# A change to a kernel

A Trainium2 kernel in Tile for eight cores. Each change is traced through the code before it is run; then its result is given, and at the end why.

## The inputs

From the reference program:

~~~python
D_MODEL = 1024
BATCH = 1
SEQ = 256
DEPTH = 2
CHUNK = 64
HEAD_DIM = 64
A_HEADS = 8
A_WIDTH = A_HEADS * HEAD_DIM
A_LEFT_CHUNKS = 8
A_BAND = (A_LEFT_CHUNKS + 1) * CHUNK
REL_CLIP = 256
POOL_WINDOWS = (2, 4, 8, 16)
POOL_GROUPS = 4
POOL_GROUP_DIM = 128
B_WIDTH = POOL_GROUPS * POOL_GROUP_DIM
C_HEADS = 4
C_QK_WIDTH = C_HEADS * 2 * HEAD_DIM
C_V_DIM = 2 * HEAD_DIM
C_WIDTH = C_HEADS * C_V_DIM
Q_BLOCK = 128
ROPE_THETA = 500000.0
ROPE_DIM = HEAD_DIM // 4
N_BRANCH = 3
IN_SIZES = [A_WIDTH] * 3 + [B_WIDTH] + [C_QK_WIDTH] * 2 + [C_WIDTH] + [D_MODEL] * N_BRANCH
D_IN = sum(IN_SIZES)
N_EXPERTS = 64
TOP_K = 8
N_GROUPS = 8
TOPK_GROUPS = 4
EXPERT_DIM = 256
ROUTED_SCALE = 2.5
DISPATCH_BLOCK = 128
DN_ALPHA = (2 * DEPTH) ** 0.25
DN_BETA = (8 * DEPTH) ** -0.25
LN_EPS = 1e-5
RMS_EPS = 1e-5
kernel_name = "hybrid_chunk_causal_moe_trunk"
_drawn_inputs = setup_float32
def setup_float32(seed: int = 0) -> dict:
    key = jax.random.key(0)
    ks = jax.random.split(key, 24)
    L, D, E, F = DEPTH, D_MODEL, N_EXPERTS, EXPERT_DIM
    def nrm(k, shape, scale):
        return jax.random.normal(k, shape, jnp.float32) * scale
    return {
        "x": nrm(ks[0], (BATCH, SEQ, D), 1.0),
        "w_in": nrm(ks[1], (L, D, D_IN), D ** -0.5),
        "rel_bias": nrm(ks[2], (L, A_HEADS, 2 * REL_CLIP + 1), 0.2),
        "pool_w": nrm(ks[3], (L, POOL_GROUPS, POOL_GROUP_DIM, POOL_GROUP_DIM), POOL_GROUP_DIM ** -0.5),
        "pool_scale": 1.0 + nrm(ks[4], (L, B_WIDTH), 0.05),
        "lambda_q1": nrm(ks[5], (L, HEAD_DIM), 0.1),
        "lambda_k1": nrm(ks[6], (L, HEAD_DIM), 0.1),
        "lambda_q2": nrm(ks[7], (L, HEAD_DIM), 0.1),
        "lambda_k2": nrm(ks[8], (L, HEAD_DIM), 0.1),
        "subln_g": 1.0 + nrm(ks[9], (L, C_V_DIM), 0.05),
        "w_branch_a": nrm(ks[10], (L, A_WIDTH, D), A_WIDTH ** -0.5),
        "w_branch_b": nrm(ks[11], (L, B_WIDTH, D), B_WIDTH ** -0.5),
        "w_branch_c": nrm(ks[12], (L, C_WIDTH, D), C_WIDTH ** -0.5),
        "w_out": nrm(ks[13], (L, D, D), D ** -0.5 * DN_BETA),
        "ln1_g": 1.0 + nrm(ks[14], (L, D), 0.05),
        "ln1_b": nrm(ks[15], (L, D), 0.02),
        "router_w": nrm(ks[16], (L, D, E), D ** -0.5),
        "router_bias": nrm(ks[17], (L, E), 0.01),
        "expert_w_gate_up": nrm(ks[18], (L, E, D, 2 * F), D ** -0.5),
        "expert_w_down": nrm(ks[19], (L, E, F, D), F ** -0.5 * DN_BETA),
        "shared_w_gate_up": nrm(ks[20], (L, D, 2 * F), D ** -0.5),
        "shared_w_down": nrm(ks[21], (L, F, D), F ** -0.5 * DN_BETA),
        "ln2_g": 1.0 + nrm(ks[22], (L, D), 0.05),
        "ln2_b": nrm(ks[23], (L, D), 0.02),
    }
def setup_float32(seed=0):
    import zlib
    import numpy as np
    out = dict(_drawn_inputs(seed))
    spreads = {}
    factors = {}
    for name, (base, spread) in spreads.items():
        noise = np.random.default_rng([zlib.crc32(name.encode()), seed]).standard_normal(out[name].shape)
        drawn = base * np.exp(spread * noise) if base else spread * noise
        out[name] = __import__('jax').numpy.asarray(drawn.astype(out[name].dtype))
    for name, factor in factors.items():
        out[name] = (out[name] * factor).astype(out[name].dtype)
    return out
def setup_inputs():
    return {k: jnp.asarray(v).astype(jnp.bfloat16) for k, v in setup_float32(0).items()}
~~~

## The kernel

This version passes the check below. Parts that the changes do not touch are left out, as marked.

~~~python
import numpy as np
import concourse.bass as bass
from concourse import mybir
BF = mybir.dt.bfloat16
F16 = mybir.dt.float16
F32 = mybir.dt.float32
ALU = mybir.AluOpType
ACT = mybir.ActivationFunctionType
AX = mybir.AxisListType
ALL = ("core_a", "core_b", "hbm")
GROUPS = [list(range(8))]
CAP = 4.9
ALPHA = 4 ** 0.25
NEG = -60000.0
def input_shard_spec():
    return {
        "rel_bias": (None, ("core_b", "hbm"), None),
        "pool_w": (None, ("core_a", "core_b"), None, None),
        "pool_scale": (None, ("core_a", "core_b")),
        "w_branch_a": (None, None, ALL),
        "w_branch_b": (None, None, ALL),
        "w_branch_c": (None, None, ALL),
        "expert_w_gate_up": (None, ALL, None, None),
        "expert_w_down": (None, ALL, None, None),
        "shared_w_down": (None, ALL, None),
    }
# ... lines 27 to 73 left out
def kernel(tc, ins, outs):
    import contextlib
    with contextlib.ExitStack() as st:
        st.enter_context(tc.manual_schedule())
        _Kernel(tc, ins, outs, st).run()
class _Kernel:
    def __init__(self, tc, ins, outs, st):
        self.tc, self.ins, self.outs, self.nc = tc, ins, outs, tc.nc
        self.pool = st.enter_context(tc.sbuf_pool(name="sb", bufs=1))
        self.wp = st.enter_context(tc.sbuf_pool(name="wp", bufs=1))
        self.ep = st.enter_context(tc.sbuf_pool(name="ep", bufs=8))
        self.wk = st.enter_context(tc.sbuf_pool(name="wk", bufs=1))
        self.psum = st.enter_context(tc.psum_pool(name="ps", bufs=8))
        self.hist = []
        self.gate = None
        self.turn = 0
    def bank(self, name, dt=F32):
        return self.psum.tile([128, 512 if dt == F32 else 1024], dt, tag="b", name=name)
    def after(self, inst, prev, why):
        self.tc.add_manual_dep(inst, prev.name, mybir.DependencyInfo(mybir.DependencyClass.Sync, mybir.DependencyReason.DATA), reason=why)
# ... lines 94 to 110 left out
    def load_wz(self, l, depth, between=None):
        wz = self.wp.tile([128, 8, 896], BF, name="wz", tag="wz")
# ... lines 113 to 115 left out
        def part(cols):
            for base, off, o in cols:
                self.load(wz[:, :, o:o + 128], src[:, :, bass.ds(off + base, 128)], depth)
# ... lines 119 to 123 left out
    def load_bias(self, l, G, depth):
        for h in range(2):
            rb = self.ins["rel_bias"][l, h]
            for i in range(2):
                self.load(G[:, h, i, :], bass.AP(tensor=rb.tensor, offset=rb.offset + 1 + 128 * i, ap=[[1, 128], [1, 256]]), depth)
    def load_mixer_a(self, l, depth, G=None):
        wp, ins, load = self.wp, self.ins, self.load
        d = {}
        if G is None:
            G = wp.tile([128, 2, 2, 256], BF, name="G", tag="G")
            self.load_bias(l, G, depth)
        d["G"] = G
        pw = d["pw"] = wp.tile([128, 128], BF, name="pw", tag="pw")
        load(pw[:], ins["pool_w"][l, 0], depth)
        psc = d["psc"] = wp.tile([128, 1], BF, name="psc", tag="psc")
        load(psc[:], ins["pool_scale"][l].rearrange("(d o) -> d o", o=1), depth)
        sg = d["sg"] = wp.tile([128, 1], BF, name="sg", tag="sg")
        load(sg[:], ins["subln_g"][l].rearrange("(d o) -> d o", o=1), depth)
        return d
    def load_mixer_b(self, l, d, depth):
        wp, ins, load = self.wp, self.ins, self.load
        wa = d["wa"] = wp.tile([128, 4, 128], BF, name="wa", tag="wa")
        wb = d["wb"] = wp.tile([128, 4, 128], BF, name="wb", tag="wb")
        wc = d["wc"] = wp.tile([128, 4, 128], BF, name="wc", tag="wc")
        load(wa[:], ins["w_branch_a"][l].rearrange("(r p) c -> p r c", p=128), depth)
        load(wb[:], ins["w_branch_b"][l].rearrange("(r p) c -> p r c", p=128), depth)
        def rest():
            load(wc[:], ins["w_branch_c"][l].rearrange("(r p) c -> p r c", p=128), depth)
# ... lines 152 to 154 left out
        if l == 0:
            wo = d["wo"] = self.wk.tile([128, 1024], BF, name="wo0", tag="fd")
            load(wo[:], ins["w_out"][l, bass.ds(self.pid * 128, 128), :], depth)
    def load_wo(self, l, d, depth):
        wo = d["wo"] = self.wp.tile([128, 8, 1024], BF, name="wo", tag="wo")
        s = self.ins["w_out"][l].rearrange("(r p) c -> p r c", p=128)
        for r in range(0, 8, 2):
            self.load(wo[:, r:r + 2, :], s[:, r:r + 2, :], depth)
    def load_router(self, l, d, depth):
        wp, ins, load = self.wp, self.ins, self.load
        rw = d["rw"] = wp.tile([128, 8, 64], BF, name="rw", tag="rw")
        load(rw[:], ins["router_w"][l].rearrange("(k p) c -> p k c", p=128), depth)
        rbb = d["rbb"] = wp.tile([32, 64], BF, name="rbb", tag="rbb")
        load(rbb[:], ins["router_bias"][l].partition_broadcast(32), depth)
    def load_shared(self, l, d, depth):
        wp, ins, load = self.wp, self.ins, self.load
        wsg = d["wsg"] = wp.tile([128, 8, 64], BF, name="wsg", tag="wsg")
        ssrc = ins["shared_w_gate_up"][l].rearrange("(k p) c -> p k c", p=128)
        for u in range(2):
            load(wsg[:, :, 32 * u:32 * u + 32], ssrc[:, :, bass.ds(self.pid * 32 + 256 * u, 32)], depth)
        wsd = d["wsd"] = wp.tile([32, 1024], BF, name="wsd", tag="wsd")
        load(wsd[:], ins["shared_w_down"][l], depth)
    def expert_parts(self, l, experts):
        def parts():
            for p in range(4):
                for e in (2 * p, 2 * p + 1):
                    s = self.ins["expert_w_gate_up"][l, e].rearrange("(k p) c -> p k c", p=128)
                    gu = experts[e][0] = self.ep.tile([128, 8, 512], BF, name="gu", tag="gu")
                    for h in range(2):
                        self.load(gu[:, 4 * h:4 * h + 4, :], s[:, 4 * h:4 * h + 4, :])
                        yield
                for e in (2 * p, 2 * p + 1):
                    experts[e][1] = self.ep.tile([128, 2, 1024], BF, name="dn", tag="dn")
                    self.load(experts[e][1][:], self.ins["expert_w_down"][l, e].rearrange("(k p) c -> p k c", p=128))
                    yield
        it, done = parts(), [0]
        def upto(n):
            while done[0] < min(n, 24):
                next(it)
                done[0] += 1
        return upto
    def layer_norm(self, t32, l, which, outs):
        nc, wk, V, mm = self.nc, self.wk, self.nc.vector, self.nc.tensor.matmul
        mv = self.mv
        jk = wk.tile([128, 256], F16, name="jk2", tag="at")
# ... lines 200 to 206 left out
        var = wk.tile([128, 1], F32, name="var", tag="var")
        V.tensor_scalar(out=var[:], in0=pm[:, 0:1], scalar1=pm[:, 2:3], scalar2=pm[:, 1:2], op0=ALU.mult, op1=ALU.add)
        rstd = wk.tile([128, 1], F32, name="rstd", tag="rstd")
        nc.gpsimd.tensor_tensor(out=rstd[:], in0=var[:], in1=self.mhalf[:], op=ALU.pow)
        u = wk.tile([128, 256], F32, name="u", tag="u")
        V.scalar_tensor_tensor(out=u[:], in0=t32[:], scalar=pm[:, 0:1], in1=self.lnb[:, l, 2 * which, :], op0=ALU.subtract, op1=ALU.mult)
        for o in outs:
            V.scalar_tensor_tensor(out=o[:], in0=u[:], scalar=rstd[:], in1=self.lnb[:, l, 2 * which + 1, :], op0=ALU.mult, op1=ALU.add)
    def warm(self, n):
        b = self.bank("warm")
        for _ in range(n):
            g = self.nc.tensor.matmul(b[:], lhsT=self.zero[:, 0:128], rhs=self.zero[:], start=True, stop=True)
        return g.ins
    def collective(self, outs, sems=1):
        self.turn = 1 - self.turn
        return self.tc.collective(replica_groups=GROUPS, shared_outs=outs, sems=sems, stream=self.turn)
    def run(self):
        nc, tc, ins, pool, wk, bank = self.nc, self.tc, self.ins, self.pool, self.wk, self.bank
        V, S, mm = nc.vector, nc.scalar, nc.tensor.matmul
# ... lines 226 to 234 left out
        self.zero = pool.tile([128, 512], F16, name="zero")
# ... lines 236 to 238 left out
        xin = [wk.tile([128, 1024], BF, name=f"xin{i}", tag="ysl", bufs=2) for i in range(2)]
        identb = pool.tile([128, 128], BF, name="identb")
        tab = pool.tile([128, common.shape[1]], F16, name="tab")
        ptab = pool.tile([128, per.shape[2]], F16, name="ptab")
        xres0 = pool.tile([128, 256], BF, name="xres0")
        lamin = pool.tile([1, 4, 2, 64], BF, name="lamin")
        lnp = wk.tile([4, 2, 4, 256], BF, name="lnp", tag="ysb")
# ... lines 246 to 250 left out
        G0 = self.wp.tile([128, 2, 2, 256], BF, name="G", tag="G")
        wz, more = self.load_wz(0, 0, lambda: self.load_bias(0, G0, 0))
        mix = self.load_mixer_a(0, 0, G0)
# ... lines 254 to 264 left out
        more_experts = self.expert_parts(0, experts)
# ... lines 266 to 275 left out
        cut["ones"] = pool.tile([128, 128], F16, name="ones")[:]
        V.memset(cut["ones"], 1.0)
        flag = pool.tile([128, 4], F32, name="flag")
        identa = pool.tile([128, 128], F16, name="identa")[:]
        one32 = pool.tile([1, 128], F32, name="one32")
        V.memset(one32[:], 1.0)
        mv = self.mv = pool.tile([128, 3], F32, name="mv")
        mhalf = self.mhalf = pool.tile([128, 1], F32, name="mhalf")
        V.memset(mhalf[:], -0.5)
        epsv = self.epsv = pool.tile([128, 3], F32, name="epsv")
        V.memset(epsv[:], 0.0)
        V.memset(epsv[:, 1:2], 256e-5)
        xTc = wk.tile([128, 8, 256], BF, name="xT0", tag="xc")
# ... lines 289 to 297 left out
        lnb = self.lnb = pool.tile([128, 2, 4, 256], BF, name="lnb")
        lamv = pool.tile([128, 2], F32, name="lamv")
        vm = pool.tile([128, 2, 2, 128], F16, name="vm")
        blk32 = self.blk32 = pool.tile([128, 128], F32, name="blk32")
        sel4b = pool.tile([4, 128], BF, name="sel4b")
        LAM0 = [0.8 - 0.6 * float(np.exp(-0.3 * l)) for l in range(2)]
        P = nc.gpsimd
        lp = wk.tile([1, 2, 2, 64], F32, name="lp", tag="th", bufs=2)
        ls = pool.tile([1, 2, 2], F32, name="ls")
        ld = pool.tile([1, 2], F32, name="ld")
        def setup_lambda(step):
            if step == 0:
                V.tensor_tensor(out=lp[:], in0=lamin[:, 0:4:2], in1=lamin[:, 1:4:2], op=ALU.mult)
                V.tensor_reduce(out=ls[:], in_=lp[:], axis=AX.X, op=ALU.add)
                S.activation(ls[:], ls[:], ACT.Exp)
                V.tensor_sub(ld[:], ls[:, 0, :], ls[:, 1, :])
                for l in range(2):
                    P.tensor_copy(vm[:, l, 0, 0:64], cut["ones"][:, 0:64])
                    P.tensor_scalar_mul(vm[:, l, 0, 64:128], cut["ones"][:, 0:64], flag[:, 1:2])
            elif step == 1:
                pl = bank("pl")
                mm(pl[:, 0:2], lhsT=one32[:], rhs=ld[:], start=True, stop=True)
                return lambda: S.copy(lamv[:], pl[:, 0:2])
            else:
                l = step - 2
                P.tensor_scalar(out=lamv[:, l:l + 1], in0=lamv[:, l:l + 1], scalar1=LAM0[l], scalar2=flag[:, 3:4], op0=ALU.add, op1=ALU.mult)
                P.tensor_scalar_add(lamv[:, l:l + 1], lamv[:, l:l + 1], flag[:, 0:1])
                P.tensor_scalar(out=vm[:, l, 1, 0:64], in0=cut["ones"][:, 0:64], scalar1=lamv[:, l:l + 1], scalar2=flag[:, 1:2], op0=ALU.mult, op1=ALU.mult)
                P.tensor_scalar_mul(vm[:, l, 1, 64:128], cut["ones"][:, 0:64], lamv[:, l:l + 1])
        def setup_tables():
            V.tensor_copy(blk32[:], cut["blk"])
            V.tensor_copy(sel4b[:], cut["sel4"][0:4, :])
        def setup_params():
            pbs = []
            for l in range(2):
                for a in range(2):
                    pb = bank("pb")
                    mm(pb[:], lhsT=sel4b[:], rhs=lnp[:, l, 2 * a:2 * a + 2, :], start=True, stop=True)
                    pbs.append((lnb[:, l, 2 * a:2 * a + 2, :].rearrange("p a f -> p (a f)"), pb))
            return lambda: [S.copy(o, pb[:]) for o, pb in pbs]
        V.tensor_copy(flag[:], ptab[:, 768:772])
        V.tensor_scalar_mul(identa, ident, flag[:, 0:1])
        slot_q = lambda c: (c % 2) * 4 + c // 2
        xres = xres0
        xT = None
        for l in range(2):
            if l == 0:
                moving = lambda c: xTc[:, c, :]
                r3 = lambda ap: ap
            else:
                moving = lambda c: xT[:, :, slot_q(c), :]
                r3 = lambda ap: ap.rearrange("p (r t) -> p r t", t=32)
                xTc = wk.tile([128, 8, 256], F16, name="xTc", tag="xc")
                for a in range(2):
                    (V.tensor_copy if a else nc.gpsimd.tensor_copy)(xTc[:].rearrange("p (j a) (r t) -> p a r j t", a=2, r=8)[:, a], xT[:, :, 4 * a:4 * a + 4, :])
            Y = wk.tile([128, 8, 384], F16, name="Y", tag="rx", bufs=2)
            with self.collective([Y[:]]) as cc:
                mt = wk.tile([128, 4096], F16, name="mt", tag="mt")
# ... lines 356 to 360 left out
                msg = wk.tile([128, 384], F16, name="msg", tag="msg")
# ... lines 362 to 364 left out
                if l:
                    more_experts(3)
                kc = wk.tile([128, 256], F16, name="kc", tag="kc")
                S.copy(kc[:], bk[:, 0:256])
                qc = wk.tile([128, 256], F16, name="qc", tag="qc")
                if not l:
                    self.warm(3)
                for k in range(8):
                    mm(r3(bq[:, 0:256]), lhsT=wz[:, k, 0:128], rhs=moving(k), start=k == 0, stop=k == 7)
                    if k == 5:
                        mm(bp_[:, 0:256], lhsT=cut["perm"], rhs=kc[:], start=True, stop=True)
                S.mul(qc[:], bq[:, 0:256], 0.125)
                kr = wk.tile([128, 256], F16, name="kr", tag="kr")
                k1 = wk.tile([128, 256], F16, name="k1", tag="k1")
                qr = wk.tile([128, 256], F16, name="qr", tag="qr")
                q1 = wk.tile([128, 256], F16, name="q1", tag="q1")
                V.tensor_mul(kr[:], kc[:], cos)
                V.tensor_mul(k1[:], bp_[:, 0:256], sin)
                V.tensor_add(kr[:], kr[:], k1[:])
                V.tensor_mul(qr[:], qc[:], cos)
                def perm_q():
                    mm(bp_[:, 256:512], lhsT=cut["perm"], rhs=qc[:], start=True, stop=True)
                def project_values(part=(0, 1), hook=None, hook_at=1):
                    for i in part:
                        bv = bank("bv")
                        for k in range(8):
                            mm(bv[:, 0:256], lhsT=xTc[:, k, 128 * i:128 * i + 128], rhs=wz[:, k, 256:512], start=k == 0, stop=k == 7)
                            if k == hook_at and hook is not None:
                                hook()
                        S.copy(vt[:, i, :], bv[:, 0:256])
                        nc.gpsimd.tensor_tensor(out=vh[:, i], in0=vt[:, i, 0:128].unsqueeze(1).to_broadcast([128, 2, 128]), in1=vm[:, l], op=ALU.mult)
                def score():
                    V.tensor_mul(q1[:], bp_[:, 256:512], sin)
                    V.tensor_add(qr[:], qr[:], q1[:])
                    G = mix["G"]
                    sc_ = [bank(f"s{h}") for h in range(2)]
                    for h in range(2):
                        for i in (1, 0):
                            n = 128 * (i + 1)
                            dst = sc_[h][:, 128 * i:128 * i + n]
                            mm(dst, lhsT=qr[64 * h:64 * h + 64, 128 * i:128 * i + 128], rhs=kr[64 * h:64 * h + 64, 0:n], start=True, stop=False)
                            lo = 256 - n
                            mm(dst, lhsT=identa, rhs=G[:, h, i, lo:256][:, ::-1], start=False, stop=False)
                            mm(sc_[h][:, 128 * i + n - 64:128 * i + n], lhsT=cut["mrow"][0:1, 0:128], rhs=cut["mrow"][0:1, 128:192], start=False, stop=True)
                    return sc_
                nmx = wk.tile([128, 2, 2], F32, name="nmx", tag="nmx")
                sm = wk.tile([128, 2, 2], F32, name="sm", tag="sm")
                rs = wk.tile([128, 2, 2], F32, name="rs", tag="rs")
                def softmax(sc_):
                    for h in range(2):
                        for i in (1, 0):
                            n = 128 * (i + 1)
                            src = sc_[h][:, 128 * i:128 * i + n]
                            V.tensor_reduce(out=nmx[:, h, i:i + 1], in_=src, axis=AX.X, op=ALU.max, negate=True)
                            S.activation(pA[:, h, 128 * i:128 * i + n], src, ACT.Exp, bias=nmx[:, h, i:i + 1], accum_out=sm[:, h, i:i + 1])
                    for h in range(2):
                        V.reciprocal(rs[:, h], sm[:, h])
                        for i in (1, 0):
                            n = 128 * (i + 1)
                            V.tensor_scalar_mul(pA[:, h, 128 * i:128 * i + n], pA[:, h, 128 * i:128 * i + n], rs[:, h, i:i + 1])
                def pool_mix():
                    pmx = bank("pmx")
                    for i in range(2):
                        mm(pmx[:, 0:128], lhsT=vt[:, i, 128:256], rhs=mg[:, 128 * i:128 * i + 128], start=i == 0, stop=i == 1)
                    mx = wk.tile([128, 128], F16, name="mx", tag="mx")
                    S.copy(mx[:], pmx[:, 0:128])
                    return mx
                if l:
                    project_values((0,), perm_q)
                    box = []
                    def attend():
                        box.append(score())
                        softmax(box[0])
                    project_values((1,), attend, 3)
                else:
                    self.warm(2)
                    perm_q()
                    self.warm(4)
                    sc_ = score()
                    setup_lambda(0)
                    lam_copy = setup_lambda(1)
                    self.warm(2)
                    softmax(sc_)
                    lam_copy()
                    setup_lambda(2)
                    project_values()
                last_gate = [None]
                def gates(b):
                    bg = bank("bg")
                    for k in range(8):
                        last_gate[0] = mm(r3(bg[:, 0:256]), lhsT=wz[:, k, 512 + 128 * b:640 + 128 * b], rhs=moving(k), start=k == 0, stop=k == 7)
                    return lambda: S.activation(gt[:, b, :], bg[:, 0:256], ACT.Tanh, scale=0.5)
                late = [gates(0)] if l else []
                mx = pool_mix()
                for h in range(2):
                    pt = bank("ptP", F16)
                    for n in range(3):
                        nc.tensor.transpose(pt[:, n * 128:n * 128 + 128], pA[:, h, n * 128:n * 128 + 128], ident)
                    (V.tensor_copy if h else S.copy)(pT[:, h], pt[:, 0:384])
                oC = bank("oC")
                V.memset(oC[:].rearrange("p (i d) -> p i d", i=2)[:, :, 128:129], (128 * 1e-5) ** 0.5)
# ... lines 466 to 470 left out
                pyb = bank("pyb")
                mm(pyb[:, 0:128], lhsT=mix["pw"][:], rhs=mx[:], start=True, stop=True)
                jk = wk.tile([128, 129], F16, name="jk", tag="jk")
                ms = wk.tile([128, 2], F32, name="ms", tag="ms")
# ... lines 475 to 477 left out
                sg32 = wk.tile([128, 1], F32, name="sg32", tag="sg32")
                V.tensor_scalar(out=sg32[:], in0=mix["sg"][:], scalar1=1.0 - LAM0[l], scalar2=flag[:, 1:2], op0=ALU.mult, op1=ALU.mult)
                V.tensor_scalar_add(sg32[:], sg32[:], flag[:, 0:1])
                psc32 = wk.tile([128, 1], F32, name="psc32", tag="psc32")
                V.tensor_copy(psc32[:], mix["psc"][:])
                V.tensor_scalar_mul(msg[:, 256:384], pyb[:, 0:128], psc32[:])
                on = wk.tile([128, 2, 128], F16, name="on", tag="on")
                S.mul(on[:, 0, :], oC[:, 0:128], ms[:, 0:1])
                V.tensor_scalar_mul(on[:, 1, :], oC[:, 256:384], ms[:, 1:2])
                self.warm(5)
                poT = bank("poT", F16)
                for i in range(2):
# ... lines 490 to 492 left out
                for b in range(l, 3):
                    late.append(gates(b))
                    if b == l:
                        self.gate = last_gate[0].ins
                        more_experts(5 if l else 4)
                for f in late:
                    f()
# ... lines 500 to 502 left out
                xa = wk.tile([128, 256], F32, name="xa", tag="xa")
                V.tensor_scalar_mul(xa[:], xres[:], ALPHA)
                if l:
                    self.warm(2)
                cc.wait_inc(cc.sems[0], inc, acquire=[Y[:]])
            part_out = l == 0
            if part_out:
                hr = wk.tile([128, 8, 256], F16, name="hr", tag="rx", bufs=2)
            else:
                hr = wk.tile([128, 8, 32], F16, name="M", tag="M", bufs=1)
            with self.collective([hr[:]]) as cc:
                bA, bB, bC = bank("bA"), bank("bB"), bank("bC")
                for r in range(4):
                    mm(bA[:, 0:256], lhsT=mix["wa"][:, r, :], rhs=Y[:, r, 0:256], start=r == 0, stop=r == 3)
                for r in range(4):
                    mm(bB[:, 0:256].rearrange("p (a t) -> p a t", a=2), lhsT=mix["wb"][:, r, :], rhs=Y[:, 2 * r:2 * r + 2, 256:384], start=r == 0, stop=r == 3)
                for r in range(4):
                    mm(bC[:, 0:256], lhsT=mix["wc"][:, r, :], rhs=Y[:, 4 + r, 0:256], start=r == 0, stop=r == 3)
                for b, bk in enumerate((bA, bB, bC)):
                    V.scalar_tensor_tensor(out=ma[:, b, :], in0=gt[:, b, :], scalar=1.0, in1=bk[:, 0:256], op0=ALU.add, op1=ALU.mult)
                    if b == 1:
                        V.tensor_add(ma[:, 0, :], ma[:, 0, :], ma[:, 1, :])
                if part_out:
                    finish_params = setup_params()
                else:
                    self.warm(7)
                mg_ = wk.tile([128, 256], F16, name="mgd", tag="mgd")
                gm_ = V.tensor_add(mg_[:], ma[:, 0, :], ma[:, 2, :])
                if part_out:
                    hsb = wk.tile([128, 2, 1024], F16, name="hsb", tag="ysb")
                    tot = 0
                    for i in range(2):
                        for n in range(2):
                            bo = bank("bo")
                            mm(bo[:], lhsT=mg_[:, i::2], rhs=mix["wo"][:, 512 * n:512 * n + 512], start=True, stop=True)
                            (S.copy if n else V.tensor_copy)(hsb[:, i, 512 * n:512 * n + 512], bo[:])
                        tot += cc.remote_dma_broadcast_einops(hr[64 * i:64 * i + 64], hsb[:, i, :], remote_sem=cc.sems[0],
                                                              rearrange="R (S t) (j f) -> S (j t) R f", sizes=dict(t=16, j=4))
                    finish_params()
                    g = self.warm(5)
                else:
                    tot = cc.remote_dma_broadcast_einops(hr[:], mg_[:], remote_sem=cc.sems[0], rearrange="R p (S t) -> S p R t")
                    g = gm_.ins
                self.gate = g
                more_experts(8 if l else 7)
                cc.wait_inc(cc.sems[0], tot, acquire=[hr[:]])
            x1t = wk.tile([128, 2, 1024], F16, name="x1t", tag="rx", bufs=2)
            wtok = wk.tile([128, 2, 8], F16, name="wtok", tag="wtok")
            with self.collective([x1t[:], wtok[:]], sems=2) as cc:
                bh = bank("bh")
                for r in range(8):
                    if part_out:
                        mm(bh[:, 0:256], lhsT=cut["q2"], rhs=hr[:, r, :], start=r == 0, stop=r == 7)
                    else:
                        for j in range(4):
                            mm(bh[32 * j:32 * j + 32, 0:256], lhsT=hr[:, r, :], rhs=mix["wo"][:, r, 256 * j:256 * j + 256], start=r == 0, stop=r == 7, tile_position=(0, 32 * j))
                t1 = wk.tile([128, 256], F32, name="t1", tag="t")
                V.scalar_tensor_tensor(out=t1[:], in0=bh[:, 0:256], scalar=0.5, in1=xa[:], op0=ALU.mult, op1=ALU.add, accum_out=mv[:, 0:1])
                x1 = wk.tile([128, 256], F32, name="x1", tag="x1")
                x1h = wk.tile([128, 256], F16, name="x1h", tag="x16")
# ... lines 563 to 566 left out
                rbh = wk.tile([32, 64], F32, name="rbh", tag="rbh")
                nc.gpsimd.tensor_scalar_add(rbh[:], mix["rbb"][:], 0.5)
                x1l = wk.tile([128, 256], F16, name="x1l", tag="x1l")
                gx = V.tensor_sub(x1l[:], x1[:], x1h[:])
                ptx = bank("ptx", F16)
                x32 = wk.tile([128, 2, 256], F16, name="x32", tag="x32")
                blg = bank("blg")
                for n, part in enumerate((x1h, x1l)):
                    for a in range(2):
                        nc.tensor.transpose(ptx[:, 256 * n + a * 128:256 * n + (a + 1) * 128], part[:, a * 128:(a + 1) * 128], ident)
                    (V.tensor_copy if n else S.copy)(x32[:, n, :], ptx[:, 256 * n:256 * n + 256])
                    for c in range(8):
                        s = slot_q(c)
                        mm(blg[0:32, 0:64], lhsT=x32[:, n, 32 * s:32 * s + 32], rhs=mix["rw"][:, c, :], start=n + c == 0, stop=n + c == 8)
                self.gate = gx.ins
                more_experts(10)
                rth = wk.tile([32, 64], F32, name="rth", tag="rth")
                S.activation(rth[:], blg[0:32, 0:64], ACT.Tanh, scale=0.5)
                ch = wk.tile([32, 64], F32, name="ch", tag="ch")
                V.scalar_tensor_tensor(out=ch[:], in0=rth[:], scalar=0.5, in1=rbh[:], op0=ALU.mult, op1=ALU.add)
                sc = wk.tile([32, 64], F32, name="sc", tag="sc")
                nc.gpsimd.tensor_scalar(out=sc[:], in0=rth[:], scalar1=0.5, scalar2=0.5, op0=ALU.mult, op1=ALU.add)
                g8 = wk.tile([32, 8, 8], F32, name="g8", tag="g8")
                for g in range(8):
                    V.max(out=g8[:, g, :], in_=ch[:, 8 * g:8 * g + 8])
                gs = wk.tile([32, 8], F32, name="gs", tag="gs")
                V.tensor_add(gs[:], g8[:, :, 0], g8[:, :, 1])
                gm = wk.tile([32, 8], F32, name="gm", tag="gm")
                V.max(out=gm[:], in_=gs[:])
                pen = wk.tile([32, 8], F32, name="pen", tag="pen")
                V.tensor_scalar(out=pen[:], in0=gs[:], scalar1=gm[:, 3:4], scalar2=1.0, op0=ALU.is_ge, op1=ALU.subtract)
                mk = wk.tile([32, 64], F32, name="mk", tag="mk")
                V.scalar_tensor_tensor(out=mk[:].rearrange("p (g e) -> p g e", g=8), in0=pen[:].unsqueeze(2).to_broadcast([32, 8, 8]), scalar=1e30,
                                       in1=ch[:].rearrange("p (g e) -> p g e", g=8), op0=ALU.mult, op1=ALU.add)
                t8 = wk.tile([32, 8], F32, name="t8", tag="t8")
                g = V.max(out=t8[:], in_=mk[:])
                ws = wk.tile([32, 64], F32, name="ws", tag="ws")
                wsum = wk.tile([32, 1], F32, name="wsum", tag="wsum")
                V.scalar_tensor_tensor(out=ws[:], in0=mk[:], scalar=t8[:, 7:8], in1=sc[:], op0=ALU.is_ge, op1=ALU.mult, accum_out=wsum[:])
                V.reciprocal(wsum[:], wsum[:])
                self.gate = g.ins
                more_experts(99)
                w16 = wk.tile([32, 64], F16, name="w16", tag="w16")
                V.tensor_scalar(out=w16[:], in0=ws[:], scalar1=wsum[:], scalar2=1.25, op0=ALU.mult, op1=ALU.mult)
                self.warm(1)
                totw = 0
                for i in range(2):
# ... lines 614 to 616 left out
            yr = wk.tile([128, 8, 256], F16, name="yr", tag="rx", bufs=2)
            with self.collective([yr[:]]) as cc:
                xTs = wk.tile([128, 8, 2, 128], F16, name="xTs", tag="xc")
                for h in range(2):
# ... lines 621 to 624 left out
                    S.copy(xTs[:, 4 * h:4 * h + 4].rearrange("p c i t -> p (c i t)"), pt[:])
                self.warm(3)
                mov1 = lambda c: xTs[:, c].rearrange("p i t -> p (i t)")
                bs = bank("bs")
                for c in range(8):
                    mm(bs[0:64, 0:256], lhsT=mix["wsg"][:, c, :], rhs=mov1(c), start=c == 0, stop=c == 7)
                ths = wk.tile([32, 256], F32, name="ths", tag="u")
                S.activation(ths[:], bs[0:32, 0:256], ACT.Tanh, scale=0.5)
                us = wk.tile([32, 256], F32, name="us", tag="xa")
                S.mul(us[:], bs[32:64, 0:256], 0.5)
                hs = wk.tile([32, 2, 128], F16, name="hs", tag="hs")
                self.warm(4)
                msk = wk.tile([128, 2, 8], F16, name="msk", tag="msk")
                g = V.tensor_single_scalar(out=msk[:], in_=wtok[:], scalar=0.0, op=ALU.is_gt)
                w32 = wk.tile([128, 2, 8], F32, name="w32", tag="w32")
                nc.gpsimd.tensor_copy(w32[:], wtok[:])
                bp = bank("bp")
                mm(bp[:, 0:8], lhsT=cut["tri"], rhs=msk[:, 0, :], start=True, stop=True)
                mm(bp[:, 8:16], lhsT=cut["tri"], rhs=msk[:, 1, :], start=True, stop=False)
                mm(bp[:, 8:16], lhsT=cut["ones"], rhs=msk[:, 0, :], start=False, stop=True)
                mm(bp[:, 16:24], lhsT=cut["ones"], rhs=msk[:, 0, :], start=True, stop=False)
                mm(bp[:, 16:24], lhsT=cut["ones"], rhs=msk[:, 1, :], start=False, stop=True)
                yb = [bank(f"yb{n}") for n in range(4)]
                posm = wk.tile([128, 2, 8], F32, name="posm", tag="posm")
                V.scalar_tensor_tensor(out=posm[:], in0=bp[:, 0:16].rearrange("p (i e) -> p i e", i=2), scalar=1.0, in1=msk[:], op0=ALU.add, op1=ALU.mult)
                sels, selws, xgs, ups, ysls = {}, {}, {}, {}, {}
                mo = wk.tile([128, 4096], F16, name="mo", tag="mt")
                def sel_stage(p):
                    sel = mo[:, 2048 + 256 * p:2304 + 256 * p].rearrange("p (i s) -> p i s", i=2)
                    for i in range(2):
                        for q in range(2):
                            e = 2 * p + q
                            V.tensor_scalar(out=sel[:, i, 64 * q:64 * q + 64], in0=cut["iota"], scalar1=posm[:, i, e:e + 1], scalar2=None, op0=ALU.is_equal)
                    sels[p] = sel
                def selw_stage(p):
                    sel = mo[:, 3072 + 256 * p:3328 + 256 * p].rearrange("p (i s) -> p i s", i=2)
                    for i in range(2):
                        for q in range(2):
                            e = 2 * p + q
                            nc.gpsimd.tensor_scalar(out=sel[:, i, 64 * q:64 * q + 64], in0=sels[p][:, i, 64 * q:64 * q + 64], scalar1=w32[:, i, e:e + 1], scalar2=None, op0=ALU.mult)
                    selws[p] = sel
                def gather_stage(p):
                    xg = mo[:, 1024 * (p % 2):1024 * (p % 2) + 1024].rearrange("p (c s) -> p c s", c=8)
                    for h in range(2):
                        bx = bank("bx")
                        for c in range(4):
                            for i in range(2):
                                mm(bx[:, 128 * c:128 * c + 128], lhsT=x1t[:, i, (4 * h + c) * 128:(4 * h + c + 1) * 128], rhs=sels[p][:, i, :], start=i == 0, stop=i == 1)
                        (V.tensor_copy if h else S.copy)(xg[:, 4 * h:4 * h + 4, :].rearrange("p c s -> p (c s)"), bx[:])
                    xgs[p] = xg
                def up_stage(p):
                    bh_ = bank("bgu")
                    for q in range(2):
                        gu = experts[2 * p + q][0]
                        for f in range(4):
                            o = 256 * (f // 2) + 128 * q + 64 * (f % 2)
                            for c in range(8):
                                mm(bh_[:, o:o + 64], lhsT=gu[:, c, 128 * f:128 * f + 128], rhs=xgs[p][:, c, 64 * q:64 * q + 64], start=c == 0, stop=c == 7)
                    th = wk.tile([128, 256], F32, name="th", tag="th", bufs=2)
                    S.activation(th[:], bh_[:, 0:256], ACT.Tanh, scale=0.5)
                    V.scalar_tensor_tensor(out=th[:], in0=th[:], scalar=1.0, in1=bh_[:, 0:256], op0=ALU.add, op1=ALU.mult)
                    ht = wk.tile([128, 2, 2, 64], F16, name="ht", tag="ht", bufs=2)
                    V.tensor_mul(ht[:].rearrange("p q f s -> p (q f s)"), th[:], bh_[:, 256:512])
                    ups[p] = ht
                def down_stage(p):
                    ht = ups[p]
                    ysl = wk.tile([128, 1024], F16, name="ysl", tag="ysl", bufs=2)
                    ysls[p] = ysl
                    bys = []
                    def drain(n):
                        if p == 3:
                            V.tensor_copy(ysl[:, 512 * n:512 * n + 256], bys[n][:, 0:256])
                            S.copy(ysl[:, 512 * n + 256:512 * n + 512], bys[n][:, 256:512])
                        else:
                            (S.copy if n else V.tensor_copy)(ysl[:, 512 * n:512 * n + 512], bys[n][:])
                    for n in range(2):
                        by = bank("by")
                        bys.append(by)
                        for f in range(2):
                            for q in range(2):
                                mm(by[64 * q:64 * q + 64, :], lhsT=ht[:, q, f, :], rhs=experts[2 * p + q][1][:, f, 512 * n:512 * n + 512], start=f == 0, stop=f == 1, tile_position=(0, 64 * q))
                        if n == 0 or p < 3:
                            drain(n)
                    return lambda: drain(1)
                def scatter_stage(p):
                    for i in range(2):
                        for n in range(2):
                            mm(yb[2 * i + n][:], lhsT=swt[:, p, i, :], rhs=ysls[p][:, 512 * n:512 * n + 512], start=False, stop=p == 3)
                for p in range(3):
                    sel_stage(p)
                gather_stage(0)
                V.scalar_tensor_tensor(out=ths[:], in0=ths[:], scalar=1.0, in1=bs[0:32, 0:256], op0=ALU.add, op1=ALU.mult)
                V.tensor_mul(hs[:].rearrange("p i t -> p (i t)"), ths[:], us[:])
                sel_stage(3)
                gather_stage(1)
                mxc = wk.tile([128, 1], F32, name="mxc", tag="mxc")
                V.tensor_reduce(out=mxc[:], in_=bp[:, 16:24], axis=AX.X, op=ALU.max)
                mxi = wk.tile([128, 1], mybir.dt.int32, name="mxi", tag="mxi")
                V.tensor_copy(mxi[:], mxc[:])
                up_stage(0)
                for p in range(4):
                    selw_stage(p)
                swt = wk.tile([128, 4, 2, 128], F16, name="swt", tag="swt")
                gather_stage(2)
                if l == 0:
                    wz, more = self.load_wz(1, CAP)
                    mix_n = self.load_mixer_a(1, CAP)
                nmax = nc.values_load(mxi[0:1, 0:1], min_val=0, max_val=256)
                up_stage(1)
                down_stage(0)
                for i in range(2):
                    for n in range(2):
                        mm(yb[2 * i + n][:], lhsT=hs[:, i, :], rhs=mix["wsd"][:, 512 * n:512 * n + 512], start=True, stop=False)
                bsw = bank("bsw", F16)
                for k in range(4):
                    for i in range(2):
                        nc.tensor.transpose(bsw[:, (2 * k + i) * 128:(2 * k + i + 1) * 128], selws[k][:, i, :], ident)
                S.copy(swt[:].rearrange("p a i t -> p (a i t)"), bsw[:])
                gather_stage(3)
                up_stage(2)
                down_stage(1)
                scatter_stage(0)
                down_stage(2)
                up_stage(3)
                scatter_stage(1)
                scatter_stage(2)
                drain3 = down_stage(3)
                with tc.If(nmax > 64):
                    wov = wk.tile([128, 2, 8], F16, name="wov", tag="wov")
                    V.scalar_tensor_tensor(out=wov[:], in0=posm[:], scalar=64.5, in1=w32[:], op0=ALU.is_ge, op1=ALU.mult)
                    with tc.For_i(0, 8) as e:
                        we = wk.tile([128, 2, 1], F16, name="we", tag="we")
                        V.tensor_copy(we[:], wov[:, :, bass.ds(e, 1)])
                        bw = bank("bw")
                        for i in range(2):
                            mm(bw[:, 128 * i:128 * i + 128], lhsT=we[:, i, :].to_broadcast([128, 128]), rhs=ident, start=True, stop=True)
                        wb = wk.tile([128, 256], F16, name="wb", tag="wb")
                        S.copy(wb[:], bw[:, 0:256])
                        for f in range(2):
                            fg = wk.tile([128, 2, 8, 128], BF, name="fg", tag="ysb")
                            fd = wk.tile([128, 1024], BF, name="fd", tag="fd")
                            for u in range(2):
                                nc.gpsimd.dma_start(out=fg[:, u], in_=ins["expert_w_gate_up"][l, bass.ds(e, 1)].rearrange("o (k p) c -> p (o k) c", p=128)[:, :, 256 * u + 128 * f:256 * u + 128 * f + 128])
                            nc.gpsimd.dma_start(out=fd[:], in_=ins["expert_w_down"][l, bass.ds(e, 1), 128 * f:128 * f + 128, :].rearrange("o p c -> (o p) c"))
                            bf = bank("bf")
                            for u in range(2):
                                for c in range(8):
                                    mm(bf[:, 256 * u:256 * u + 256], lhsT=fg[:, u, c, :], rhs=mov1(c), start=c == 0, stop=c == 7)
                            fth = wk.tile([128, 256], F32, name="fth", tag="th", bufs=2)
                            S.activation(fth[:], bf[:, 0:256], ACT.Tanh, scale=0.5)
                            V.scalar_tensor_tensor(out=fth[:], in0=fth[:], scalar=1.0, in1=bf[:, 0:256], op0=ALU.add, op1=ALU.mult)
                            V.tensor_mul(fth[:], fth[:], bf[:, 256:512])
                            fh = wk.tile([128, 256], F16, name="fh", tag="ht", bufs=2)
                            V.tensor_mul(fh[:], fth[:], wb[:])
                            for i in range(2):
                                for n in range(2):
                                    mm(yb[2 * i + n][:], lhsT=fh[:, 128 * i:128 * i + 128], rhs=fd[:, 512 * n:512 * n + 512], start=False, stop=False)
                drain3()
                scatter_stage(3)
                ysb = wk.tile([128, 2, 1024], F16, name="ysb", tag="ysb", bufs=1)
                tot = 0
                for i in range(2):
                    for n in range(2):
                        (S.copy if n else V.tensor_copy)(ysb[:, i, 512 * n:512 * n + 512], yb[2 * i + n][:])
                    tot += cc.remote_dma_broadcast_einops(yr[64 * i:64 * i + 64], ysb[:, i, :], remote_sem=cc.sems[0],
                                                          rearrange="R (S t) (j f) -> S (j t) R f", sizes=dict(t=16, j=4))
                V.tensor_scalar_mul(x1[:], x1[:], ALPHA)
                g = self.warm(5)
                self.warm(6 if l else 7)
                if l == 0:
                    self.gate = g
# ... lines 796 to 800 left out
            if last:
                rx = wk.tile([128, 2, 1024], BF, name="xlast", tag="rx", bufs=2)
            else:
                rx = wk.tile([128, 8, 256], F16, name="xT", tag="rx", bufs=2)
            with self.collective([rx[:]], sems=1 + last) as cc:
# ... lines 806 to 808 left out
                t2 = wk.tile([128, 256], F32, name="t2", tag="t")
                V.scalar_tensor_tensor(out=t2[:], in0=bt[:, 0:256], scalar=1.0, in1=x1[:], op0=ALU.mult, op1=ALU.add, accum_out=mv[:, 0:1])
                if not last:
                    x2 = wk.tile([128, 256], F32, name="x2", tag="x2")
                    x2h = wk.tile([128, 256], F16, name="x2h", tag="x16")
# ... lines 814 to 817 left out
                    xm = wk.tile([128, 256], F16, name="xm", tag="x32")
                    g = S.copy(xm[:], pt[:, 0:256])
                    self.warm(6)
                    inc = cc.remote_dma_broadcast_einops(rx[:], xm[:], remote_sem=cc.sems[0], repeat="R p f -> S p R f")
                    cc.wait_inc(cc.sems[0], inc, acquire=[rx[:]])
                    more_experts = self.expert_parts(1, experts_n)
                    self.gate = g.ins
                    rest()
# ... lines 826 to 828 left out
                    xT = rx[:].rearrange("p r (c t) -> p r c t", c=8)
                    xres, mix, experts = x2, mix_n, experts_n
                else:
                    xo = wk.tile([128, 256], BF, name="xo", tag="x16")
# ... lines 833 to 839 left out
~~~

## The check

Each version is built for the chip and then run in the instruction-level simulator with its race detector on. The run must end, and the outputs must be finite and agree with the reference within bounds. A version can fail by a data race, a semaphore race, a deadlock, NaN or inf, wrong values, a read of memory that it has not written, or a refusal by the build. The simulator fills memory that was never written with NaN and refuses most reads of bytes that still belong to an earlier tile. Tile gives a tile its slot at its first write; tiles of one tag take their slots in the order in which the code first writes them, while other ready work may be reordered; a deadlock over slots is found when the kernel is built.

## Change 1, to the kernel above

~~~diff
--- before.py
+++ after.py
@@ -443,7 +443,7 @@
                     sc_ = score()
                     setup_lambda(0)
                     lam_copy = setup_lambda(1)
-                    self.warm(2)
+                    self.warm(5)
                     softmax(sc_)
                     lam_copy()
                     setup_lambda(2)
@@ -579,7 +579,7 @@
                         s = slot_q(c)
                         mm(blg[0:32, 0:64], lhsT=x32[:, n, 32 * s:32 * s + 32], rhs=mix["rw"][:, c, :], start=n + c == 0, stop=n + c == 8)
                 self.gate = gx.ins
-                more_experts(10)
+                more_experts(10 if l else 9)
                 rth = wk.tile([32, 64], F32, name="rth", tag="rth")
                 S.activation(rth[:], blg[0:32, 0:64], ACT.Tanh, scale=0.5)
                 ch = wk.tile([32, 64], F32, name="ch", tag="ch")
@@ -633,7 +633,13 @@
                 us = wk.tile([32, 256], F32, name="us", tag="xa")
                 S.mul(us[:], bs[32:64, 0:256], 0.5)
                 hs = wk.tile([32, 2, 128], F16, name="hs", tag="hs")
+                V.scalar_tensor_tensor(out=ths[:], in0=ths[:], scalar=1.0, in1=bs[0:32, 0:256], op0=ALU.add, op1=ALU.mult)
+                V.tensor_mul(hs[:].rearrange("p i t -> p (i t)"), ths[:], us[:])
                 self.warm(4)
+                yb = [bank(f"yb{n}") for n in range(4)]
+                for i in range(2):
+                    for n in range(2):
+                        mm(yb[2 * i + n][:], lhsT=hs[:, i, :], rhs=mix["wsd"][:, 512 * n:512 * n + 512], start=True, stop=False)
                 msk = wk.tile([128, 2, 8], F16, name="msk", tag="msk")
                 g = V.tensor_single_scalar(out=msk[:], in_=wtok[:], scalar=0.0, op=ALU.is_gt)
                 w32 = wk.tile([128, 2, 8], F32, name="w32", tag="w32")
@@ -644,7 +650,6 @@
                 mm(bp[:, 8:16], lhsT=cut["ones"], rhs=msk[:, 0, :], start=False, stop=True)
                 mm(bp[:, 16:24], lhsT=cut["ones"], rhs=msk[:, 0, :], start=True, stop=False)
                 mm(bp[:, 16:24], lhsT=cut["ones"], rhs=msk[:, 1, :], start=False, stop=True)
-                yb = [bank(f"yb{n}") for n in range(4)]
                 posm = wk.tile([128, 2, 8], F32, name="posm", tag="posm")
                 V.scalar_tensor_tensor(out=posm[:], in0=bp[:, 0:16].rearrange("p (i e) -> p i e", i=2), scalar=1.0, in1=msk[:], op0=ALU.add, op1=ALU.mult)
                 sels, selws, xgs, ups, ysls = {}, {}, {}, {}, {}
@@ -703,18 +708,14 @@
                         for f in range(2):
                             for q in range(2):
                                 mm(by[64 * q:64 * q + 64, :], lhsT=ht[:, q, f, :], rhs=experts[2 * p + q][1][:, f, 512 * n:512 * n + 512], start=f == 0, stop=f == 1, tile_position=(0, 64 * q))
-                        if n == 0 or p < 3:
-                            drain(n)
-                    return lambda: drain(1)
-                def scatter_stage(p):
-                    for i in range(2):
+                        drain(n)
+                def scatter_stage(p, tok=(0, 1)):
+                    for i in tok:
                         for n in range(2):
                             mm(yb[2 * i + n][:], lhsT=swt[:, p, i, :], rhs=ysls[p][:, 512 * n:512 * n + 512], start=False, stop=p == 3)
                 for p in range(3):
                     sel_stage(p)
                 gather_stage(0)
-                V.scalar_tensor_tensor(out=ths[:], in0=ths[:], scalar=1.0, in1=bs[0:32, 0:256], op0=ALU.add, op1=ALU.mult)
-                V.tensor_mul(hs[:].rearrange("p i t -> p (i t)"), ths[:], us[:])
                 sel_stage(3)
                 gather_stage(1)
                 mxc = wk.tile([128, 1], F32, name="mxc", tag="mxc")
@@ -732,9 +733,6 @@
                 nmax = nc.values_load(mxi[0:1, 0:1], min_val=0, max_val=256)
                 up_stage(1)
                 down_stage(0)
-                for i in range(2):
-                    for n in range(2):
-                        mm(yb[2 * i + n][:], lhsT=hs[:, i, :], rhs=mix["wsd"][:, 512 * n:512 * n + 512], start=True, stop=False)
                 bsw = bank("bsw", F16)
                 for k in range(4):
                     for i in range(2):
@@ -744,11 +742,6 @@
                 up_stage(2)
                 down_stage(1)
                 scatter_stage(0)
-                down_stage(2)
-                up_stage(3)
-                scatter_stage(1)
-                scatter_stage(2)
-                drain3 = down_stage(3)
                 with tc.If(nmax > 64):
                     wov = wk.tile([128, 2, 8], F16, name="wov", tag="wov")
                     V.scalar_tensor_tensor(out=wov[:], in0=posm[:], scalar=64.5, in1=w32[:], op0=ALU.is_ge, op1=ALU.mult)
@@ -774,12 +767,17 @@
                             S.activation(fth[:], bf[:, 0:256], ACT.Tanh, scale=0.5)
                             V.scalar_tensor_tensor(out=fth[:], in0=fth[:], scalar=1.0, in1=bf[:, 0:256], op0=ALU.add, op1=ALU.mult)
                             V.tensor_mul(fth[:], fth[:], bf[:, 256:512])
-                            fh = wk.tile([128, 256], F16, name="fh", tag="ht", bufs=2)
+                            fh = wk.tile([128, 256], F16, name="fh", tag="kr")
                             V.tensor_mul(fh[:], fth[:], wb[:])
                             for i in range(2):
                                 for n in range(2):
                                     mm(yb[2 * i + n][:], lhsT=fh[:, 128 * i:128 * i + 128], rhs=fd[:, 512 * n:512 * n + 512], start=False, stop=False)
-                drain3()
+                down_stage(2)
+                up_stage(3)
+                scatter_stage(1)
+                scatter_stage(2, (0,))
+                down_stage(3)
+                scatter_stage(2, (1,))
                 scatter_stage(3)
                 ysb = wk.tile([128, 2, 1024], F16, name="ysb", tag="ysb", bufs=1)
                 tot = 0
~~~

### Trace

1. The diff, hunk by hunk.
 - `self.warm(2)` becomes `self.warm(5)` in the layer 0 score path: one "warm" bank, three more matmuls.
 - `more_experts(10)` becomes 9 in layer 0: one expert load moves behind a later gate.
 - The two vector instructions that finish `ths` and `hs` move up next to `us`. `yb` and its four shared-expert matmuls (`start=True`) move above `bp`.
 - `down_stage` drains both halves itself and returns nothing. `scatter_stage` gets `tok`.
 - The old places of `hs`, `yb` and the four matmuls are deleted.
 - `tc.If` moves above `down_stage(2)`, `up_stage(3)` and the later scatters. `fh` moves from tag "ht" (bufs=2) to tag "kr" (bufs=1). The scatter of pair 2 is split round `down_stage(3)`.

2. `warm(5)`. `b = self.bank("warm")` runs once per call, so the bank count is unchanged. Each matmul is `start=True, stop=True` into that bank from `self.zero`, which earlier `warm(3)` and `warm(2)` calls also read. Two score banks, `pl` and `bp_` are alive here; none is written by it. Only PE time is added.

3. `more_experts(9)`. `upto(n)` advances a generator while `done[0] < min(n, 24)`. In layer 0 the sequence is 4, 7, 9, 99: the trips end at 4, 7, 9, 24. Each pair yields four gu halves and two dn loads, so item 10 is the fourth gu half of pair 1 (items 7 to 10). It is now issued after `self.gate = g.ins`, where `g` is the `V.max` into `t8`. No other printed load lies between the calls, so load order is kept. Half of `experts[3][0]` comes later, but `up_stage(1)` is emitted after `more_experts(99)`. The body of `load` is left out; a gate it uses was emitted earlier, so no backward edge appears.

4. Who writes the operands of the moved shared-expert block? `S.activation(ths[:], bs[0:32, 0:256]...)` and `S.mul(us[:], bs[32:64, 0:256], 0.5)` precede. Then vector writes `ths` with one PSUM input, `bs[0:32]`, and one SBUF input; the Trainium skill allows a VectorE instruction at most one tensor input from PSUM, so this is legal. `hs` is [32, 2, 128] F16, written in full by the multiply, whose SBUF inputs both start at partition 0. The matmul takes `hs[:, i, :]` as [32,128] and `wsd` as [32,512], giving [128,512]: one bank. `wsd` is loaded in `load_shared` beside `wsg`, which this block already read a few lines earlier, so its name exists; the DMA-to-matmul wait is a tile dependency.

5. Does the early vector work block the queue? It needs only `bs` and scalar results emitted before it; `msk` and `posm` follow it. The PE reaches the `wsd` matmuls after `warm(4)` and waits for `hs`, which does not depend on any later PE instruction. No cycle here.

6. Do four early `yb` banks exhaust the eight slots of tag "b"? At the first `yb` write, `bs` has had its last read in code order, and the warm bank has no reader. So 4 live; `bp` makes 5, until `mxc` reads `bp[:, 16:24]`. `gather_stage(0)` takes two `bx` (7), each drained at once by S or V; `gather_stage(1)` takes two more, reusing the drained ones if needed. After `mxc`: 4 plus `bgu`, or two `by`, or `bsw`. At the `If`: 4 `yb`, every `by` of pairs 0 and 1 drained, `bgu` of pair 2 read out by `V.tensor_mul(ht...)`. So `bw` and `bf` find four slots. Every slot wait is met by an instruction earlier in code order.

7. Accumulation in `yb`. Each bank gets one `start=True` matmul covering all 128 partitions and 512 columns, then only `start=False`. The Trainium skill says a first matmul clears the bits of its own 2 KiB bank and written quadrants; `bp`, `bx`, `by` and the warm bank are other live tiles, so their flags cannot clear `yb`. The overflow block adds with `start=False, stop=False` before the last scatter; addition order does not alter the sum beyond rounding.

8. Scatter coverage. Pair 0: both i. Pair 1: both. Pair 2: i=0, then i=1 after `down_stage(3)`. Pair 3: both, `stop=True`. Each (p, i, n) occurs once, and every bank closes before the `ysb` copies.

9. Tag "ysl", bufs=2. `ysl`0 and `ysl`1 fill it. `ysl`2 is first written in `down_stage(2)`, after `scatter_stage(0)` released 0. `ysl`3 is first written in `down_stage(3)`, after `scatter_stage(1)` released 1. `scatter_stage(2, (1,))` still reads `ysl`2, which sits in the other slot. Could the split scatter starve `ysl`3? No: it needs the slot of `ysl`1, not that of `ysl`2.

10. Tag "ht". `ht`2 is written in `up_stage(2)` before the `If` and read by `down_stage(2)` after it, so it lives across the overflow loop. `ht`0 and `ht`1 were read by `down_stage(0)` and `(1)`. With `fh` off this tag, `ht`3 takes a free slot after the `If`.

11. Tag "kr". `kr` is [128,256] F16, 512 bytes per partition, the same as `fh`. Its last reader is `score()` of that layer. In the loop, the trip f=1 write of `fh` waits for the four `yb` matmuls of f=0, which precede it; layer 1's `kr` comes after the whole block. Tag "th": `fth` follows `th`2, whose last read precedes the `If`; `th`3 follows the block.

12. What else must survive the `If`? Pair 3's `xg` lies in `mo` columns 1024 to 2047, and `swt`, `ysl`1, `posm`, `w32` and `xTs` are separate tags. The loop writes `wov`, `we`, `wb`, `fg`, `fd`, `fth`, `fh` only. `fg` on "ysb" precedes `ysb`. Condition `nmax` is loaded before `up_stage(1)`.

13. `drain` for p=3 lets V read columns 0:256 and S read 256:512 of one bank, for n=0 and now n=1 inline. The Trainium skill calls two engines on one bank a collision even for reads. Both are accesses to one tile `by`, and Tile serializes a same-bank pair of two engines within a tensor, so this closes. `bys.append(by)` precedes `drain(n)`. No caller of the removed `drain3` remains.

14. Weighing. No fault was found. The riskiest new accesses are `fh` in the "kr" slot and `ht`2 held across the `If`; the first is closed by `kr` being last read in `score()`, the second by `fh` leaving tag "ht". The early hold on four banks closes by the count in step 6. Residual doubt lies in the left-out load code and builder handling of tiles open across the `If`. The forecast is that it passes.

Verdict before the run: it passes the check (chance of passing: 90 in 100).

### Result

The version passed the check.

## Why change 1 passed

A near version deadlocked:

~~~text
concourse.bass_interp.DeadlockException: Deadlock detected!
Tile fh_1176 (needed by I-1128, BassTileConditionalBlock from kernel.py::745) is waiting for a slot of tag 'ht' of pool 'wk' (bufs=2); only 1 of that tag's slots is held (by ht_1109), but this control-flow block can't start until as many are free as its body uses.
If the tiles on a line above must be live at the same time, raise bufs= for their tag or give some of them another tag.
Core 0, ins I-1216, InstMatmult from kernel.py::710 deadlocked waiting for instruction I-1188, InstMatmult from kernel.py::765 to start in instruction I-1216
[cut]
~~~

From that version to this one:

~~~diff
--- before.py
+++ after.py
@@ -768,5 +768,5 @@
                             V.scalar_tensor_tensor(out=fth[:], in0=fth[:], scalar=1.0, in1=bf[:, 0:256], op0=ALU.add, op1=ALU.mult)
                             V.tensor_mul(fth[:], fth[:], bf[:, 256:512])
-                            fh = wk.tile([128, 256], F16, name="fh", tag="ht", bufs=2)
+                            fh = wk.tile([128, 256], F16, name="fh", tag="kr")
                             V.tensor_mul(fh[:], fth[:], wb[:])
                             for i in range(2):
~~~

The risky place is `ht` of pair 2. `up_stage(2)` writes it before `tc.If(nmax > 64)`, and `down_stage(2)` now reads it after, so the tile lives across the block. The line that keeps this right is `fh = wk.tile([128, 256], F16, name="fh", tag="kr")`: the block then asks nothing of "ht". The "kr" slot is free, since `kr` is last read by the score matmuls in `score()`.

The near version kept `tag="ht", bufs=2`. The message gives the deciding rule: a control-flow block can't start until as many slots of a tag are free as its body uses. `fh` is allocated in `for f in range(2)`, so the body likely counts two; the message prints no count. One slot was held by ht_1109, likely pair 2's. Its release needs the matmuls of `down_stage(2)`, likely I-1216, which stand behind the block's I-1188, likely a `bf` matmul. The block waits for a release that comes after itself.

The passing kernel also had `fh` on "ht". There every `down_stage` call, `drain3 = down_stage(3)` included, stood before the `If`, so no `ht` was still to be read.

On a chip. No chip run of this version is shown, and a pass in the simulator leaves that open.

The trace in hindsight. The forecast was right. Steps 10, 11 and 14 decided it: pair 2's `ht` is held across the block, `fh` has left that tag, and `kr` is dead after `score()`. None states that the block needs as many slots of "ht" free at entry as its body uses; the near message supplies that.

Step 12 is false in "The loop writes `wov`, `we`, `wb`, `fg`, `fd`, `fth`, `fh` only": `wov` is written before `For_i`, and the loop also writes the banks `bw` and `bf` and accumulates into `yb`. Step 6 covers those banks: four `yb` leave four of eight. Its list after `mxc` leaves out the `bx` banks of `gather_stage(2)` and `gather_stage(3)`, which are drained before the `If`.

Step 2 is false in calling `bp_` alive at `warm(5)`: its last printed read is the `q1` multiply in `score()`, which comes before that call. The verdict does not turn on it.

The pass settles step 14's doubt about tiles open across the `If` for the build, and the order of the left-out `load` code for the simulator. Step 3 rested partly on that code.

To carry over. When a Tile conditional block is moved ahead of a tile's last reader, count for each tag the slots the block's body uses against the slots still held at its entry. Where none of the tiles of that tag that the body uses holds a slot at entry (unlike `yb` here), fewer slots are free than the body uses, and the held slot's only release has to come after the block (here `tc.manual_schedule()` keeps the written order), the build deadlocks, even with another slot free. Held slots alone do no harm: the four `yb` banks are held across this block, and enough slots of tag "b" stay free.
